# A change to a kernel

A Trainium2 kernel in Tile. Each change is traced through the code before it is run; then its result is given, and at the end why.

## The inputs

From the reference program:

~~~python
D_MODEL = 2048
BATCH = 1
SEQ = 256
DEPTH = 1
NSA_HEADS = 8
NSA_GROUPS = 2
NSA_HPG = NSA_HEADS // NSA_GROUPS
NSA_HD = 128
CMP_LEN = 32
CMP_STRIDE = 16
CMP_HID = 256
SLC_LEN = 64
SLC_TOPK = 16
WINDOW = 512
Q_BLOCK = 128
ML_HEADS = 4
ML_DQK = 128
ML_DV = 256
ML_CHUNK = 64
ML_CONV = 4
D_FF = 5632
FFN_CONV = 3
ALPHA = (2 * DEPTH) ** 0.25
BETA = (8 * DEPTH) ** -0.25
LN_EPS = 1e-5
NEG_INF = -1e30
IN_SIZES = (NSA_HEADS * NSA_HD, 3 * 2 * NSA_GROUPS * NSA_HD, 3 * NSA_HEADS,
            2 * ML_HEADS * ML_DQK, ML_HEADS * ML_DV, 2 * ML_HEADS, ML_HEADS * ML_DV, 2 * D_MODEL)
IN_COLS = (NSA_HEADS * NSA_HD + 3 * 2 * NSA_GROUPS * NSA_HD + 3 * NSA_HEADS
           + 2 * ML_HEADS * ML_DQK + ML_HEADS * ML_DV + 2 * ML_HEADS + ML_HEADS * ML_DV + 2 * D_MODEL)
kernel_name = "nsa_mlstm_convffn_hybrid"
_drawn_inputs = setup_inputs
def setup_inputs(seed: int = 0) -> dict:
    key = jax.random.key(seed)
    ks = jax.random.split(key, 24)
    def nrm(k, shape, scale):
        return jax.random.normal(k, shape, jnp.float32) * scale
    d = D_MODEL
    ml_qk_w = 2 * ML_HEADS * ML_DQK
    f_bias = jnp.linspace(3.0, 6.0, ML_HEADS)[None, :] + nrm(ks[9], (DEPTH, ML_HEADS), 0.1)
    i_bias = nrm(ks[10], (DEPTH, ML_HEADS), 0.1)
    return {
        "x": nrm(ks[0], (BATCH, SEQ, d), 1.0),
        "c": nrm(ks[1], (BATCH, d), 1.0),
        "w_ada": nrm(ks[2], (DEPTH, d, 6 * d), d ** -0.5),
        "b_ada": nrm(ks[3], (DEPTH, 6 * d), 0.01),
        "w_in": nrm(ks[4], (DEPTH, d, IN_COLS), d ** -0.5),
        "cmp_pe": nrm(ks[5], (DEPTH, 2, CMP_LEN, NSA_HD), 0.02),
        "cmp_w1": nrm(ks[6], (DEPTH, 2, CMP_LEN * NSA_HD, CMP_HID), (CMP_LEN * NSA_HD) ** -0.5),
        "cmp_w2": nrm(ks[7], (DEPTH, 2, CMP_HID, NSA_HD), CMP_HID ** -0.5),
        "ml_conv_w": nrm(ks[8], (DEPTH, ML_CONV, ml_qk_w), ML_CONV ** -0.5),
        "ml_conv_b": nrm(ks[11], (DEPTH, ml_qk_w), 0.01),
        "ml_gate_b": jnp.concatenate([i_bias, f_bias], axis=-1),
        "ml_norm_g": 1.0 + nrm(ks[12], (DEPTH, ML_HEADS * ML_DV), 0.02),
        "w_br_nsa": nrm(ks[13], (DEPTH, NSA_HEADS * NSA_HD, d), (NSA_HEADS * NSA_HD) ** -0.5),
        "w_br_ml": nrm(ks[14], (DEPTH, ML_HEADS * ML_DV, d), (ML_HEADS * ML_DV) ** -0.5),
        "w_o": nrm(ks[15], (DEPTH, d, d), BETA * d ** -0.5),
        "w_up": nrm(ks[16], (DEPTH, d, 2 * D_FF), d ** -0.5),
        "ffn_conv_w": nrm(ks[17], (DEPTH, FFN_CONV, D_FF), FFN_CONV ** -0.5),
        "ffn_conv_b": nrm(ks[18], (DEPTH, D_FF), 0.01),
        "w_down": nrm(ks[19], (DEPTH, D_FF, d), BETA * D_FF ** -0.5),
        "ln_g": 1.0 + nrm(ks[20], (DEPTH, 2, d), 0.02),
        "ln_b": nrm(ks[21], (DEPTH, 2, d), 0.01),
    }
def setup_inputs(seed=0):
    import zlib
    import numpy as np
    out = dict(_drawn_inputs(seed))
    spreads = {}
    factors = {'b_ada': 6.782,
     'cmp_pe': 198.59,
     'ml_conv_b': 23.334,
     'ml_norm_g': 92.963,
     'ffn_conv_b': 22.893,
     'ln_b': 3.865}
    for name, (base, spread) in spreads.items():
        noise = np.random.default_rng([zlib.crc32(name.encode()), seed]).standard_normal(out[name].shape)
        drawn = base * np.exp(spread * noise) if base else spread * noise
        out[name] = __import__('jax').numpy.asarray(drawn.astype(out[name].dtype))
    for name, factor in factors.items():
        out[name] = (out[name] * factor).astype(out[name].dtype)
    return out
~~~

## The kernel

This version passes the check below. Parts that the changes do not touch are left out, as marked.

~~~python
from contextlib import ExitStack
import concourse.bass as bass
import concourse.tile as tile
from concourse import mybir
from concourse._compat import with_exitstack
F32 = mybir.dt.float32
F32R = mybir.dt.float32r
AF = mybir.ActivationFunctionType
ALU = mybir.AluOpType
AX = mybir.AxisListType
PSUM = bass.MemoryType.PSUM
P = 128
S = 256
D = 2048
KD = D // P
H, G, HPG, HD = 8, 2, 4, 128
NCMP = 15
CMP_LEN, CMP_STRIDE = 32, 16
MH, MDV = 4, 256
DFF = 5632
KF = DFF // P
ALPHA = 2 ** 0.25
EPS = 1e-5
NEG = -1e30
# ... lines 25 to 34 stand in the diff
    nc = tc.nc
    dbg = dbg or {}
    def dump(name, ap):
        if name in dbg:
            nc.sync.dma_start(dbg[name], ap)
    p0 = ctx.enter_context(tc.tile_pool(name="p0", bufs=1))
    wp = ctx.enter_context(tc.tile_pool(name="wp", bufs=1))
    psm = ctx.enter_context(tc.tile_pool(name="psm", bufs=4, space=PSUM))
    psa = ctx.enter_context(tc.tile_pool(name="psa", bufs=4, space=PSUM))
    cst = p0.tile([P, C_N], F32, name="cst")
    prm = p0.tile([P, R_N], F32, name="prm")
    nc.sync.dma_start(prm, d["prm"])
    nc.sync.dma_start(cst, d["cst"])
# ... lines 48 to 53 stand in the diff
    def t2(shape, name, dt=F32):
        return p0.tile(shape, dt, name=name, tag="t2", bufs=7)
    def bank(pool, name, dt=F32):
# ... lines 57 to 73 stand in the diff
        mm(ps, a, xt[:, k, 1, :], False, False)
        mm(ps, b, xt[:, k, 0, :], False, stop)
    def mm_a(ps, xt, k, t, wh, wl, start, stop):
        xh, xl = xt[:, k, 0, t * P:(t + 1) * P], xt[:, k, 1, t * P:(t + 1) * P]
        mm(ps, xh, wh, start, False)
        mm(ps, xh, wl, False, False)
        mm(ps, xl, wh, False, stop)
# ... lines 81 to 90 left out
    cs = p0.tile([P, KD], F32, name="cs")
    nc.scalar.activation(cs, prm[:, R_C:R_C + KD], AF.Silu)
    modc = p0.tile([P, 6, KD], F32, name="modc")
    def ada_partial(u):
        acc = [p0.tile([P, 512], F32, name="acc%d" % i, tag="acc%d" % i) for i in range(2)]
        for i in range(8):
            t = load(d["w_ada"][u * 8 + i])
            for j in range(2):
                sc = cs[:, 2 * i + j:2 * i + j + 1]
                w = t[:, j * 512:(j + 1) * 512]
                if i == 0:
                    nc.vector.tensor_scalar(acc[j], w, sc, None, op0=ALU.mult)
                else:
                    nc.vector.scalar_tensor_tensor(acc[j], w, sc, acc[j], op0=ALU.mult, op1=ALU.add)
# ... lines 105 to 119 stand in the diff
                                 prm[:, R_BADA + c0:R_BADA + c0 + 2])
        nc.vector.tensor_scalar(modc[:, m_sc, 2 * p:2 * p + 2], modc[:, m_sc, 2 * p:2 * p + 2],
                                1.0, None, op0=ALU.add)
        yield
    def ada_rows(u, dst, col, c):
        for r in ada_partial(u):
            if r is None:
                yield
        acc = r
        bt = t2([P, 512], "badar")
        nc.sync.dma_start(bt, d["b_ada"][0:1, col:col + 512].to_broadcast([P, 512]))
        ps = bank(psa, "ps_adar")
        for j in range(2):
            mm(ps, ones, acc[j], j == 0, j == 1)
        nc.vector.tensor_add(dst[:, c * 512:(c + 1) * 512], ps, bt)
        yield
    def run_all(g):
        for _ in g:
            pass
    class Ticker:
        def __init__(self):
            self.q, self.credit = [], 0.0
        def add(self, g):
            self.q.append(g)
        def tick(self, n):
            self.credit += n
            while self.credit >= 1 and self.q:
                self.credit -= 1
                try:
                    next(self.q[0])
                except StopIteration:
                    self.q.pop(0)
                    self.credit += 1
        def drain(self):
            while self.q:
                run_all(self.q.pop(0))
            self.credit = 0.0
    tk = Ticker()
    gst = ExitStack()
    pg = gst.enter_context(tc.tile_pool(name="pg", bufs=1))
    hT = p0.tile([P, KD, 2, S], F32R, name="hT", tag="hT")
    nT = pg.tile([P, KD, S], F32, name="nT", tag="u16")
    xt = p0.tile([P, 2, D], F32, name="xt", tag="t16")
    for t in range(2):
        nc.sync.dma_start(xt[:, t, :], d["x"][t * P:(t + 1) * P, :])
    def ln_stats(src, nm):
        st = p0.tile([P, 4, 6], F32, name="st_" + nm, tag="st", bufs=2)
# ... lines 167 to 172 stand in the diff
        rstd(mv[:, 1:2], mv[:, 2:3], 1, nm)
# ... lines 174 to 181 stand in the diff
            for t in range(2):
# ... lines 183 to 197 stand in the diff
    identr = pa.tile([P, P], F32R, name="identr")
    maskr = pa.tile([P, P], F32R, name="maskr")
    nc.vector.tensor_copy(identr, ident)
    nc.vector.tensor_copy(maskr, msk)
# ... lines 202 to 209 stand in the diff
        if i < 4:
            return KT[:, i - 2].rearrange("p t w k -> p w t k"), "kt"
        if i < 8:
# ... lines 213 to 228 stand in the diff
                    ps = bank(psm, "ps_b")
                for k in range(kn):
                    mm_b(ps[:, (b % 2) * S:(b % 2 + 1) * S], wh, wl, bb * kn + k, hT, k0 + k,
                         k == 0, k == kn - 1)
                if b % 2 == 1:
                    dst, kind = dest_b(b // 2)
                    src = (ps.rearrange("p (w t k) -> p w t k", w=2, t=2) if kind
                           else ps.rearrange("p (a b) -> p a b", a=2))
                    if gi == 0:
# ... lines 238 to 248 stand in the diff
                        mm_a(pss[t][:, :AW], hT, k, t, wh[:, i * AW:(i + 1) * AW],
                             wl[:, i * AW:(i + 1) * AW], k == k0, k == k0 + kn - 1)
            for t in range(2):
                dst = projA[:, t, c * AW:(c + 1) * AW]
                if gi == 0:
# ... lines 254 to 338 stand in the diff
    gb = pa.tile([P, 8], F32, name="gb")
    nc.sync.dma_start(gb, d["ml_gate_b"][0:1, :].to_broadcast([P, 8]))
    gif = pa.tile([P, 2, 8], F32, name="gif")
    nc.vector.tensor_tensor(gif, projA[:, :, A_IF:A_IF + 8], gb[:, None, :].to_broadcast([P, 2, 8]),
                            op=ALU.add)
    sm = pa.tile([P, 8, 2, 4], F32, name="sm")
# ... lines 345 to 348 left out
    nc.scalar.activation(lf, lf, AF.Ln, bias=1.0)
    nc.vector.tensor_sub(lf, mn, lf)
    ps = bank(psa, "ps_F")
    mm(ps[:, 0:4], upper, lf[:, 0, :], True, True)
    mm(ps[:, 4:8], ones, lf[:, 0, :], True, False)
    mm(ps[:, 4:8], upper, lf[:, 1, :], False, True)
    nc.vector.tensor_copy(fc, ps[:, :8].rearrange("p (a b) -> p a b", a=2))
    nc.vector.tensor_sub(uc, gif[:, :, 0:4], fc)
    ps = bank(psa, "ps_uT")
    for t in range(2):
# ... lines 359 to 365 stand in the diff
        nc.tensor.transpose(ps[:, t * 4:(t + 1) * 4], mT[:, t * P:(t + 1) * P], ident[:4, :4])
# ... lines 367 to 373 stand in the diff
        for h in range(H):
            mm(ps[:, (t * H + h) * 16:(t * H + h + 1) * 16], accQ[:, h, t * P:(t + 1) * P],
               kcT[:, h // HPG, :], True, True)
    cadd = cst[:, C_CADD:C_CADD + 32].rearrange("p (t n) -> p t n", t=2)
    c01 = cst[:, C_C01:C_C01 + 32].rearrange("p (t n) -> p t n", t=2)
    nc.vector.tensor_tensor(Pc, ps[:, :256].rearrange("p (t h n) -> p t h n", t=2, h=H),
                            cadd[:, :, None, :].to_broadcast([P, 2, H, 16]), op=ALU.add)
# ... lines 381 to 383 left out
    nc.scalar.activation(Pf, Pf, AF.Exp, scale=SCALE)
# ... lines 385 to 395 left out
    def nsa_probs(g, t):
        Pt = []
        l8 = pa.tile([P, 4, 2], F32, name="l8", tag="l8", bufs=2)
        nm = pa.tile([P, 4, 2], F32, name="nm", tag="nm", bufs=2)
        mr = maskr[:, None, :]
        for b in range(2 if t == 0 else 4):
# ... lines 402 to 421 left out
            if t == 0:
                for i in range(2):
                    for w in range(2):
                        nc.scalar.activation(pt[:, i, w, :], src[:, i, w, :], AF.Exp,
                                             bias=nm[:, 2 * b + i, w:w + 1], scale=SCALE,
                                             accum_out=l8[:, 2 * b + i, w:w + 1])
            else:
                for w in range(2):
                    nc.scalar.activation(pt[:, :, w, :], src[:, :, w, :], AF.Exp,
                                         bias=nm[:, b, w:w + 1], scale=SCALE,
# ... lines 432 to 441 left out
    def nsa_out(g, t, Pt):
        psy = bank(psa, "ps_y")
        first = True
        for tt in range(t + 1):
            for w in range(2):
# ... lines 447 to 454 left out
                first = False
        ps = bank(psa, "ps_cT")
        for hh in range(HPG):
            nc.tensor.transpose(ps[:16, hh * P:(hh + 1) * P], Pc[:, t, g * HPG + hh, :], ident)
        pT = t2([P, 512], "pT")
        evac(pT[:16], ps[:16])
        mm(psy, vcm[:, g, :], pT[:16], False, True)
        src = psy.rearrange("p (h k) -> p h k", h=HPG)
# ... lines 463 to 472 stand in the diff
        for c0, cn, t0 in ((0, 256, 0), (256, 128, 128)):
            mm(ps[:, c0:c0 + cn], ident[0:4, h:h + 1].to_broadcast([4, P]), nT4[:, t0:t0 + cn], True, False)
            mm(ps[:, c0:c0 + P], maskr, identr, False, True)
        W = t2([P, 384], "W%d" % h)
# ... lines 477 to 484 stand in the diff
        pn = bank(psa, "ps_n")
        pd = bank(psa, "ps_d")
        v = lambda t: projA[:, t, A_MV + h * MDV:A_MV + (h + 1) * MDV]
        mm(pn[:, 0:256], W[:, 0:P], v(0), True, True)
        mm(pn[:, 256:512], W[:, P:2 * P], v(0), True, False)
        mm(pn[:, 256:512], W[:, 2 * P:3 * P], v(1), False, True)
# ... lines 491 to 514 left out
    def ml_out(h):
        ps = bank(psa, "ps_yT")
# ... lines 517 to 520 left out
        src = ps.rearrange("p (c s) -> p c s", c=2)
        hi = y_mlT[:, 2 * h:2 * h + 2, 0, :]
        nc.scalar.copy(hi, src)
        nc.vector.tensor_sub(y_mlT[:, 2 * h:2 * h + 2, 1, :], src, hi)
    Ws = []
    for h in range(MH):
# ... lines 527 to 532 stand in the diff
    ml_norm()
    for g in range(G):
        for t in range(2):
            Pt = nsa_probs(g, t)
            fill(1)
            nsa_out(g, t, Pt)
            if t == 0:
                for h in range(2 * g, 2 * g + 2):
                    ml_out(h)
    fill(NG0)
    dump("y_nsaT", y_nsaT.bitcast(F32))
    dump("y_mlT", y_mlT.bitcast(F32))
    ast.close()
    mst = ExitStack()
    pm = mst.enter_context(tc.tile_pool(name="pm", bufs=1))
    g1 = pm.tile([P, D], F32, name="g1")
    for c in range(4):
        tk.add(ada_rows(8 + c, g1, 2 * D + c * 512, c))
    mgT = pm.tile([P, KD, 2, S], F32R, name="mgT")
    nc.scalar.activation(gates0, gates0, AF.Sigmoid)
    for j in range(KD):
        if j < NG0:
# ... lines 555 to 616 stand in the diff
    for c in range(4):
        n2 = pm.tile([P, 2, 512], F32, name="n2", tag="n2", bufs=2)
        for t in range(2):
            nc.scalar.activation(n2[:, t, :], xz[:, t, c * 512:(c + 1) * 512], AF.Identity,
                                 bias=mv2[t][:, 1:2], scale=mv2[t][:, 2:3])
        for pp in range(2):
            ps = bank(psa, "ps_n2")
            for i in range(2):
                for t in range(2):
# ... lines 626 to 673 stand in the diff
    return a.transpose(3, 0, 2, 1, 4)
def _pack_a(w, cw):
    import numpy as np
    K, N = w.shape
    a = w.reshape(K // (2 * P), 2, P, N // cw, cw).transpose(3, 0, 2, 1, 4)
    return np.ascontiguousarray(a).reshape(N // cw * (K // (2 * P)), P, 2 * cw)
def pack(inputs):
# ... lines 681 to 686 left out
    c[:, C_ID:C_ID + P] = np.eye(P)
    c[:, C_U:C_U + P] = i[:, None] <= i[None, :]
    c[:, C_ONE:C_ONE + P] = 1.0
    c[:, C_MASK:C_MASK + P] = np.where(i[None, :] > i[:, None], NEG, 0.0)
    n = np.arange(16)
    for t in range(2):
# ... lines 693 to 698 stand in the diff
    q[:, R_BADA:R_BADA + 96] = f["b_ada"][0].reshape(96, P).T
    q[:, R_CW:R_CW + 32] = f["ml_conv_w"][0].reshape(4, 8, P).transpose(2, 1, 0).reshape(P, 32)
    q[:, R_CB:R_CB + 8] = f["ml_conv_b"][0].reshape(8, P).T
    q[:, R_FW:R_FW + 3 * KF] = f["ffn_conv_w"][0].reshape(3, KF, P).transpose(2, 1, 0).reshape(P, 3 * KF)
    q[:, R_FB:R_FB + KF] = f["ffn_conv_b"][0].reshape(KF, P).T
    q[:, R_PE:R_PE + 64] = f["cmp_pe"][0].transpose(2, 0, 1).reshape(P, 64)
# ... lines 705 to 723 left out
    kv = lambda br, k, g: w[:, 1024 + ((br * 2 + k) * 2 + g) * P:1024 + ((br * 2 + k) * 2 + g + 1) * P]
# ... lines 725 to 730 left out
    for prs in GROUPS:
        rows = slice(prs[0] * 2 * P, (prs[-1] + 1) * 2 * P)
        kn = 2 * len(prs)
        nb = 8 // kn
        a = _pack_b(bc[rows], kn).reshape(NBLK // nb, nb, P, kn * P)
        tb.append(a.transpose(0, 2, 1, 3).reshape(NBLK // nb, P, 1024))
        ta.append(_pack_a(ac[rows], AW))
    r["w_in_b"] = np.concatenate(tb)
    r["w_in_a"] = np.concatenate(ta)
    mg = np.stack([_pack_b(w[:, 5664:7712], 8), _pack_b(w[:, 7712:], 8)], 1)
# ... lines 741 to 752 stand in the diff
    import numpy as _np
    import concourse.bacc as _bacc
    import concourse.tile as _tile
    from concourse import mybir as _mybir
    from concourse.bass_utils import run_bass_kernel_spmd as _run
    nc = _bacc.Bacc("TRN2", target_bir_lowering=False, num_devices=1)
# ... lines 759 to 768 left out
~~~

## The check

Each version is built for the chip and then run in the instruction-level simulator with its race detector on. The run must end, and the outputs must be finite and agree with the reference within bounds. A version can fail by a data race, a semaphore race, a deadlock, NaN or inf, wrong values, a read of memory that it has not written, or a refusal by the build. The simulator fills memory that was never written with NaN and refuses most reads of bytes that still belong to an earlier tile. Tile gives a tile its slot at its first write; tiles of one tag take their slots in the order in which the code first writes them, while other ready work may be reordered; a deadlock over slots is found when the kernel is built. The race detector takes semaphore waits and drains, with what follows from them, as order. Queue order serves between TensorE's matmuls and transposes, except in the row-tile case below; on another engine it does not order a compute instruction's write after an earlier compute instruction's read, whatever the distance. It also counts as data races, when nothing orders them, two engines on one PSUM bank and 32-partition quadrant, reads included; two matmuls from different row tiles of one tiling mode into one bank and quadrant; and two Pool instructions in which different Q7 cores both read or both write the same 16 partitions, the cores being counted from each operand's start partition. A wait on an engine's compute instruction covers its earlier compute instructions. Most reads of SBUF or PSUM bytes last written under another tensor's name are refused, padding included.

## Change 1, to the kernel above

~~~diff
--- before.py
+++ after.py
@@ -25,10 +25,14 @@
 SCALE = HD ** -0.5
 GROUPS = [[0], [1], [2, 3], [4, 5], [6, 7]]
 NBLK = 24
+NDOWN = 3 * 11 + 2 * 6
+WB = (5, 4, 4)
+NG0 = 6
+PE_UNITS = (0, 2, 4, 6)
 ACOLS = 2592
 AW = 432
 A_IF, A_V, A_MV, A_MO = 24, 32, 544, 1568
-C_ID, C_U, C_ONE, C_MASK, C_CADD, C_C01, C_N = 0, 128, 256, 384, 512, 544, 576
+C_ID, C_U, C_ONE, C_MASK, C_CADD, C_C01, C_SEL, C_N = 0, 128, 256, 384, 512, 544, 576, 608
 (R_C, R_BADA, R_CW, R_CB, R_FW, R_FB, R_PE, R_N) = (0, 16, 112, 144, 152, 284, 328, 392)
 @with_exitstack
 def build(ctx: ExitStack, tc: tile.TileContext, d, out, dbg=None):
@@ -48,6 +52,8 @@
     ident = cst[:, C_ID:C_ID + P]
     upper = cst[:, C_U:C_U + P]
     ones = cst[:, C_ONE:C_ONE + P]
+    sel4 = cst[:, C_SEL:C_SEL + 32]
+    qsel = cst[:, C_SEL:C_SEL + 1]
     msk = cst[:, C_MASK:C_MASK + P]
     def mm(o, lhsT, rhs, start, stop):
         nc.tensor.matmul(o, lhsT, rhs, start=start, stop=stop)
@@ -57,17 +63,23 @@
         return pool.tile([P, 512], dt, name=name, tag="b")
     def load(src):
         n = src.shape[-1]
-        t = wp.tile([P, 1024], F32, name="w", tag="w", bufs=4)
+        t = wp.tile([P, 1024], F32, name="w", tag="w", bufs=WB[0])
         nc.sync.dma_start(t[:, :n], src)
         return t
     def load_split(src):
         n = src.shape[-1]
         t = load(src)
-        wh = wp.tile([P, 1024], F32R, name="wh", tag="wh", bufs=3)
-        wl = wp.tile([P, 1024], F32R, name="wl", tag="wl", bufs=3)
+        wh = wp.tile([P, 1024], F32R, name="wh", tag="wh", bufs=WB[1])
+        wl = wp.tile([P, 1024], F32R, name="wl", tag="wl", bufs=WB[2])
         nc.scalar.copy(wh[:, :n], t[:, :n])
         nc.vector.tensor_sub(wl[:, :n], t[:, :n], wh[:, :n])
         return wh, wl
+    def split_into(t, hi, lo):
+        nc.scalar.copy(hi, t)
+        nc.vector.tensor_sub(lo, t, hi)
+    def mm_c(ps, wh, wl, i, xt, k, start, stop):
+        mm(ps, wh[:, i * P:(i + 1) * P], xt[:, k].rearrange("p a b -> p (a b)"), start, False)
+        mm(ps[:, 0:S], wl[:, i * P:(i + 1) * P], xt[:, k, 0, :], False, stop)
     def mm_b(ps, wh, wl, i, xt, k, start, stop):
         a, b = wh[:, i * P:(i + 1) * P], wl[:, i * P:(i + 1) * P]
         mm(ps, a, xt[:, k, 0, :], start, False)
@@ -105,15 +117,33 @@
             if i < 7:
                 yield
         yield acc
+    def ada_pe(u):
+        ps = bank(psa, "ps_adp")
+        for i in range(8):
+            t = load(d["w_ada"][u * 8 + i])
+            for j in range(2):
+                k = 2 * i + j
+                q = 32 * (k % 4)
+                mm(ps[q:q + 32, :], cs[:, k:k + 1].to_broadcast([P, 32]), t[:, j * 512:(j + 1) * 512],
+                   k < 4, k >= 12)
+            if i < 7:
+                yield
+        acc = t2([P, 512], "adp")
+        nc.scalar.copy(acc, ps)
+        yield acc
     def ada_cols(u, m_sh, m_sc, p):
-        for r in ada_partial(u):
+        pe = u in PE_UNITS
+        for r in (ada_pe if pe else ada_partial)(u):
             if r is None:
                 yield
         acc = r
         ps = bank(psa, "ps_ada")
         for b in range(4):
-            for j in range(2):
-                mm(ps[:, b:b + 1], acc[j][:, b * P:(b + 1) * P], ones[:, 0:1], j == 0, j == 1)
+            if pe:
+                mm(ps[:, b:b + 1], acc[:, b * P:(b + 1) * P], qsel, True, True)
+            else:
+                for j in range(2):
+                    mm(ps[:, b:b + 1], acc[j][:, b * P:(b + 1) * P], ones[:, 0:1], j == 0, j == 1)
         for i, m in ((0, m_sh), (1, m_sc)):
             c0 = m * KD + 2 * p
             nc.vector.tensor_add(modc[:, m, 2 * p:2 * p + 2], ps[:, 2 * i:2 * i + 2],
@@ -167,6 +197,8 @@
         for c in range(4):
             nc.vector.bn_stats(st[:, c, :], src[:, c * 512:(c + 1) * 512])
         return ln_aggr(st, nm)
+    def nmr(mv):
+        nc.vector.tensor_scalar(mv[:, 1:2], mv[:, 0:1], mv[:, 2:3], -1.0, op0=ALU.mult, op1=ALU.mult)
     def ln_aggr(st, nm):
         mv = p0.tile([P, 3], F32, name="mv_" + nm, tag="mv", bufs=4)
         nc.vector.bn_aggr(mv[:, 0:2], st)
@@ -174,8 +206,8 @@
         return mv
     for t in range(2):
         mv = ln_stats(xt[:, t, :], "x%d" % t)
-        nc.vector.tensor_scalar(xt[:, t, :], xt[:, t, :], mv[:, 0:1], mv[:, 2:3],
-                                op0=ALU.subtract, op1=ALU.mult)
+        nmr(mv)
+        nc.scalar.activation(xt[:, t, :], xt[:, t, :], AF.Identity, bias=mv[:, 1:2], scale=mv[:, 2:3])
     for p in range(8):
         ps = bank(psa, "ps_nT")
         for i in range(2):
@@ -183,15 +215,18 @@
                 nc.tensor.transpose(ps[:, (2 * i + t) * P:(2 * i + t + 1) * P],
                                     xt[:, t, (2 * p + i) * P:(2 * p + i + 1) * P], ident)
         nc.scalar.copy(nT[:, 2 * p:2 * p + 2, :], ps.rearrange("p (a b) -> p a b", a=2))
-    def modulate(dst, src_of, m_sh, m_sc, p, nm):
+    def modulate(dst, src_of, m_sh, m_sc, p, act):
         tmp = t2([P, 2, S], "hm")
         for i in range(2):
             k = 2 * p + i
-            nc.vector.tensor_scalar(tmp[:, i, :], src_of(i), modc[:, m_sc, k:k + 1],
-                                    modc[:, m_sh, k:k + 1], op0=ALU.mult, op1=ALU.add)
+            if i == 0 and not act:
+                nc.vector.tensor_scalar(tmp[:, i, :], src_of(i), modc[:, m_sc, k:k + 1],
+                                        modc[:, m_sh, k:k + 1], op0=ALU.mult, op1=ALU.add)
+            else:
+                nc.scalar.activation(tmp[:, i, :], src_of(i), AF.Identity, bias=modc[:, m_sh, k:k + 1],
+                                     scale=modc[:, m_sc, k:k + 1])
         nc.scalar.copy(dst[:, 2 * p:2 * p + 2, 0, :], tmp)
         nc.vector.tensor_sub(dst[:, 2 * p:2 * p + 2, 1, :], tmp, dst[:, 2 * p:2 * p + 2, 0, :])
-    NG0 = 8
     gates0 = pg.tile([P, NG0, 512], F32, name="gates0")
     ast = ExitStack()
     pa = ast.enter_context(tc.tile_pool(name="pa", bufs=1))
@@ -202,8 +237,61 @@
     accC = pa.tile([P, 4, S], F32, name="accC", tag="c4")
     KT = pa.tile([P, G, 2, 2, P], F32, name="KT")
     accQ = pa.tile([P, H, S], F32, name="accQ")
-    accM = pa.tile([P, 8, S], F32, name="accM", tag="m8", bufs=2)
+    accM = pa.tile([P, 8, S], F32, name="accM", tag="m8")
     projA = pa.tile([P, 2, ACOLS], F32, name="projA")
+    def conv():
+        for b in range(8):
+            cw = lambda j: prm[:, R_CW + 4 * b + j:R_CW + 4 * b + j + 1]
+            y = t2([P, S], "cvt")
+            nc.scalar.activation(y, accM[:, b, :], AF.Identity, bias=prm[:, R_CB + b:R_CB + b + 1],
+                                 scale=cw(3))
+            for j in (2, 1, 0):
+                sh = 3 - j
+                nc.vector.scalar_tensor_tensor(y[:, sh:], accM[:, b, :S - sh], cw(j), y[:, sh:],
+                                               op0=ALU.mult, op1=ALU.add)
+            nc.scalar.activation(accM[:, b, :], y, AF.Silu)
+    kcT = pa.tile([P, 2, 16], F32, name="kcT")
+    vcm = pa.tile([16, 2, P], F32, name="vcm")
+    def compress():
+        gTs = []
+        w2t = pa.tile([P, 2, 2, P], F32, name="w2t")
+        nc.sync.dma_start(w2t, d["cmp_w2"].rearrange("p (a b c) -> p a b c", a=2, b=2))
+        for kv in range(2):
+            xe = pa.tile([P, 32, 2, 16], F32, name="xe", tag="xe")
+            nc.vector.memset(xe, 0.0)
+            ch = accC[:, 2 * kv:2 * kv + 2, :].rearrange("p g (n q) -> p q g n", q=16)
+            for a in range(2):
+                pe = prm[:, R_PE + 32 * kv + 16 * a:R_PE + 32 * kv + 16 * a + 16]
+                for g in range(2):
+                    nc.vector.tensor_tensor(xe[:, 16 * a:16 * a + 16, g, 0:NCMP],
+                                            ch[:, :, g, a:a + NCMP],
+                                            pe[:, :, None].to_broadcast([P, 16, NCMP]), op=ALU.add)
+            ps = bank(psa, "ps_hid")
+            for i in range(8):
+                t = load(d["cmp_w1"][kv * 8 + i])
+                for l in range(4):
+                    mm(ps[32 * l:32 * l + 32, :256],
+                       xe[:, 4 * i + l, :, :].rearrange("p g n -> p (g n)"),
+                       t[:, l * 256:(l + 1) * 256], i == 0, i == 7)
+                yield
+            hp = t2([P, 256], "hp")
+            nc.vector.tensor_copy(hp, ps[:, :256])
+            ps = bank(psa, "ps_hs")
+            for ho in range(2):
+                mm(ps[:, ho * 32:(ho + 1) * 32], hp[:, ho * P:(ho + 1) * P], sel4, True, True)
+            gt = pa.tile([P, 2, 32], F32, name="gT%d" % kv)
+            nc.scalar.activation(gt, ps[:, :64].rearrange("p (a b) -> p a b", a=2), AF.Gelu_apprx_tanh)
+            gTs.append(gt)
+        ps = bank(psa, "ps_kc")
+        for ho in range(2):
+            mm(ps[:, :32], w2t[:, 0, ho, :], gTs[0][:, ho, :], ho == 0, ho == 1)
+        nc.vector.tensor_copy(kcT, ps[:, :32].rearrange("p (a b) -> p a b", a=2))
+        ps = bank(psa, "ps_vc")
+        for g in range(2):
+            for ho in range(2):
+                mm(ps[:16, g * P:(g + 1) * P], gTs[1][:, ho, g * 16:(g + 1) * 16], w2t[:, 1, ho, :],
+                   ho == 0, ho == 1)
+        nc.vector.tensor_copy(vcm, ps[:16, :2 * P].rearrange("p (a b) -> p a b", a=2))
     def dest_b(i):
         if i < 2:
             return accC[:, 2 * i:2 * i + 2, :], None
@@ -213,16 +301,24 @@
             return accQ[:, 2 * i - 8:2 * i - 6, :], None
         return accM[:, 2 * i - 16:2 * i - 14, :], None
     tb = ta = 0
+    def ada_mod(p):
+        yield from ada_cols(p, 0, 1, p)
+        modulate(hT, lambda i: nT[:, 2 * p + i, :], 0, 1, p, True)
+    for p in GROUPS[0]:
+        run_all(ada_mod(p))
     for gi, prs in enumerate(GROUPS):
-        for p in prs:
-            run_all(ada_cols(p, 0, 1, p))
-            modulate(hT, lambda i: nT[:, 2 * p + i, :], 0, 1, p, "h%d" % p)
+        nxt = GROUPS[gi + 1] if gi + 1 < len(GROUPS) else []
+        if nxt:
+            for p in nxt:
+                tk.add(ada_mod(p))
+        rate = 8.8 * len(nxt) / (12 * len(prs)) if nxt else 0.9
         kn = 2 * len(prs)
         k0 = 2 * prs[0]
         nb = 8 // kn
         for b0 in range(0, NBLK, nb):
             wh, wl = load_split(d["w_in_b"][tb])
             tb += 1
+            tk.tick(rate)
             for bb in range(nb):
                 b = b0 + bb
                 if b % 2 == 0:
@@ -238,11 +334,18 @@
                         nc.scalar.copy(dst, src)
                     else:
                         nc.vector.tensor_add(dst, src, dst)
+                    if not nxt and b == 3:
+                        tk.add(compress())
+                        for p in range(8):
+                            tk.add(ada_cols(12 + p, 3, 4, p))
+                    if not nxt and b == NBLK - 1:
+                        conv()
         for c in range(6):
             pss = [bank(psm, "ps_a%d" % t) for t in range(2)]
             for pi in range(len(prs)):
                 wh, wl = load_split(d["w_in_a"][ta])
                 ta += 1
+                tk.tick(rate)
                 for i in range(2):
                     k = k0 + 2 * pi + i
                     for t in range(2):
@@ -254,85 +357,45 @@
                     nc.scalar.copy(dst, pss[t][:, :AW])
                 else:
                     nc.vector.tensor_add(dst, pss[t][:, :AW], dst)
+        if nxt:
+            tk.drain()
     dump("hT", hT.bitcast(F32))
     dump("accC", accC)
     dump("accQ", accQ)
     dump("projA", projA)
-    for p in range(8):
-        tk.add(ada_cols(12 + p, 3, 4, p))
+    def wide(w, i0, kt, xt, rate, nm):
+        r = []
+        for b in range(2):
+            ps = bank(psm, "ps_" + nm)
+            for hf in range(kt):
+                wh, wl = load_split(w[i0 + b * kt + hf])
+                for k in range(8):
+                    mm_c(ps, wh, wl, k, xt[b], hf * 8 + k, hf == 0 and k == 0,
+                         hf == kt - 1 and k == 7)
+                tk.tick(rate)
+            r.append(ps)
+        return r
+    def narrow(dst, pss):
+        for b, ps in enumerate(pss):
+            nc.scalar.copy(dst[:, b * S:(b + 1) * S], ps[:, S:])
+            nc.vector.tensor_add(dst[:, b * S:(b + 1) * S], ps[:, :S], dst[:, b * S:(b + 1) * S])
     def merge_pair(j, dst, rate):
-        ps = bank(psm, "ps_mg")
-        for b in range(2):
-            for hf in range(2):
-                wh, wl = load_split(d["w_mg"][j * 4 + b * 2 + hf])
-                for k in range(8):
-                    mm_b(ps[:, b * S:(b + 1) * S], wh, wl, k, hT, hf * 8 + k,
-                         hf == 0 and k == 0, hf == 1 and k == 7)
-                tk.tick(rate)
-        return ps
+        narrow(dst, wide(d["w_mg"], j * 4, 2, (hT, hT), rate, "mg"))
     fill_state = [0]
     def fill(n):
         for _ in range(n):
             j = fill_state[0]
             if j < NG0:
-                nc.scalar.copy(gates0[:, j, :], merge_pair(j, None, 0.9))
+                merge_pair(j, gates0[:, j, :], 0.8)
                 fill_state[0] += 1
     y_nsaT = pg.tile([P, H, 2, S], F32R, name="y_nsaT", tag="u16")
     y_mlT = p0.tile([P, 8, 2, S], F32R, name="y_mlT", tag="t16")
-    cv = pa.tile([P, 8, S], F32, name="cv", tag="m8", bufs=2)
-    for b in range(8):
-        cw = lambda j: prm[:, R_CW + 4 * b + j:R_CW + 4 * b + j + 1]
-        nc.scalar.activation(cv[:, b, :], accM[:, b, :], AF.Identity,
-                             bias=prm[:, R_CB + b:R_CB + b + 1], scale=cw(3))
-        for j in (2, 1, 0):
-            sh = 3 - j
-            nc.vector.scalar_tensor_tensor(cv[:, b, sh:], accM[:, b, :S - sh], cw(j), cv[:, b, sh:],
-                                           op0=ALU.mult, op1=ALU.add)
-    gTs = []
-    w2t = t2([P, 2, 2, P], "w2t")
-    nc.sync.dma_start(w2t, d["cmp_w2"].rearrange("p (a b c) -> p a b c", a=2, b=2))
-    for kv in range(2):
-        xe = pa.tile([P, 32, 2, 16], F32, name="xe", tag="xe")
-        nc.vector.memset(xe, 0.0)
-        ch = accC[:, 2 * kv:2 * kv + 2, :].rearrange("p g (n q) -> p q g n", q=16)
-        for a in range(2):
-            pe = prm[:, R_PE + 32 * kv + 16 * a:R_PE + 32 * kv + 16 * a + 16]
-            for g in range(2):
-                nc.vector.tensor_tensor(xe[:, 16 * a:16 * a + 16, g, 0:NCMP], ch[:, :, g, a:a + NCMP],
-                                        pe[:, :, None].to_broadcast([P, 16, NCMP]), op=ALU.add)
-        ps = bank(psa, "ps_hid")
-        for ho in range(2):
-            for i in range(4):
-                t = load(d["cmp_w1"][kv * 8 + ho * 4 + i])
-                for l in range(8):
-                    mm(ps[:, ho * 32:(ho + 1) * 32], t[:, l * P:(l + 1) * P],
-                       xe[:, 8 * i + l, :, :].rearrange("p g n -> p (g n)"),
-                       i == 0 and l == 0, i == 3 and l == 7)
-        gt = pa.tile([P, 2, 32], F32, name="gT%d" % kv)
-        nc.scalar.activation(gt, ps[:, :64].rearrange("p (a b) -> p a b", a=2), AF.Gelu_apprx_tanh)
-        gTs.append(gt)
-        fill(1)
-    nc.scalar.activation(cv, cv, AF.Silu)
-    dump("cv", cv)
-    kcT = pa.tile([P, 2, 16], F32, name="kcT")
-    vcm = pa.tile([16, 2, P], F32, name="vcm")
-    ps = bank(psa, "ps_kc")
-    for ho in range(2):
-        mm(ps[:, :32], w2t[:, 0, ho, :], gTs[0][:, ho, :], ho == 0, ho == 1)
-    nc.vector.tensor_copy(kcT, ps[:, :32].rearrange("p (a b) -> p a b", a=2))
-    ps = bank(psa, "ps_vc")
-    for g in range(2):
-        for ho in range(2):
-            mm(ps[:16, g * P:(g + 1) * P], gTs[1][:, ho, g * 16:(g + 1) * 16], w2t[:, 1, ho, :],
-               ho == 0, ho == 1)
-    nc.vector.tensor_copy(vcm, ps[:16, :2 * P].rearrange("p (a b) -> p a b", a=2))
-    dump("kcT", kcT)
-    dump("vcm", vcm)
+    misc = pa.tile([P, 4, S], F32, name="misc", tag="c4")
     gsig = pa.tile([P, 2, 24], F32, name="gsig")
     nc.scalar.activation(gsig, projA[:, :, 0:24], AF.Sigmoid)
     so = projA[:, :, A_MO:A_MO + 1024]
     nc.scalar.activation(so, so, AF.Sigmoid)
-    ngr = pa.tile([P, 1024], F32, name="ngr", tag="c4")
+    ngr = pa.tile([P, 1024], F32, name="ngr", tag="xe")
     nc.sync.dma_start(ngr, d["ml_norm_g"][0:1, :].to_broadcast([P, 1024]))
     for t in range(2):
         nc.vector.tensor_mul(so[:, t, :], so[:, t, :], ngr)
@@ -359,7 +422,7 @@
         nc.tensor.transpose(ps[:4, t * P:(t + 1) * P], uc[:, t, :], ident)
     uT = t2([4, S], "uT")
     nc.vector.tensor_copy(uT, ps[:4, :S])
-    mT = pa.tile([4, S], F32, name="mT")
+    mT = misc[0:4, 0, :]
     nc.vector.tensor_tensor_scan(mT, uT, uT, 0.0, op0=ALU.max, op1=ALU.max)
     ps = bank(psa, "ps_mc")
     for t in range(2):
@@ -367,7 +430,7 @@
     nc.vector.tensor_add(mc, fc, ps[:, :8].rearrange("p (a b) -> p a b", a=2))
     nc.scalar.activation(em, mc, AF.Exp, scale=-1.0)
     dump("mc", mc)
-    Pc = pa.tile([P, 2, H, 16], F32, name="Pc")
+    Pc = misc[:, 2, :].rearrange("p (t h n) -> p t h n", t=2, h=H)
     sc8 = pa.tile([P, 3, 16], F32, name="sc8")
     ps = bank(psa, "ps_sc")
     for t in range(2):
@@ -463,10 +526,9 @@
         hi = y_nsaT[:, g * HPG:(g + 1) * HPG, 0, t * P:(t + 1) * P]
         nc.scalar.copy(hi, src)
         nc.vector.tensor_sub(y_nsaT[:, g * HPG:(g + 1) * HPG, 1, t * P:(t + 1) * P], src, hi)
-    num = pa.tile([P, MH, 2, MDV], F32, name="num", tag="m8", bufs=2)
     stm = pa.tile([P, MH, 2, 6], F32, name="stm")
     mvm = pa.tile([P, MH, 2, 2], F32, name="mvm")
-    nT4 = pa.tile([4, S], F32, name="nT4")
+    nT4 = misc[0:4, 1, :]
     nc.vector.tensor_scalar(nT4, mT, -1.0, None, op0=ALU.mult)
     def ml_weights(h):
         ps = bank(psa, "ps_w")
@@ -477,8 +539,8 @@
         nc.scalar.activation(W[:, :256], ps[:, :256], AF.Exp, bias=uc[:, 0, h:h + 1])
         nc.scalar.activation(W[:, 256:384], ps[:, 256:384], AF.Exp, bias=uc[:, 1, h:h + 1])
         ps = bank(psa, "ps_S")
-        mm(ps[:, 0:256], cv[:, 4 + h, 0:P], cv[:, h, :], True, True)
-        mm(ps[:, 256:384], cv[:, 4 + h, P:S], cv[:, h, P:S], True, True)
+        mm(ps[:, 0:256], accM[:, 4 + h, 0:P], accM[:, h, :], True, True)
+        mm(ps[:, 256:384], accM[:, 4 + h, P:S], accM[:, h, P:S], True, True)
         nc.vector.scalar_tensor_tensor(W, ps[:, :384], SCALE, W, op0=ALU.mult, op1=ALU.mult)
         return W
     def ml_num(h, W):
@@ -527,6 +589,7 @@
         Ws.append(ml_weights(h))
         if h == 1:
             fill(1)
+    num = pa.tile([P, MH, 2, MDV], F32, name="num", tag="m8")
     for h in range(MH):
         ml_num(h, Ws[h])
     fill(1)
@@ -555,62 +618,105 @@
             gt = gates0[:, j, :]
         else:
             gt = t2([P, 512], "gt")
-            nc.scalar.activation(gt, merge_pair(j, None, 0.75), AF.Sigmoid)
-        ps = bank(psm, "ps_br")
-        for b, y in ((0, y_nsaT), (1, y_mlT)):
-            wh, wl = load_split(d["w_br"][j * 2 + b])
-            for k in range(8):
-                mm_b(ps[:, b * S:(b + 1) * S], wh, wl, k, y, k, k == 0, k == 7)
-            tk.tick(0.75)
+            merge_pair(j, gt, 0.55)
+            nc.scalar.activation(gt, gt, AF.Sigmoid)
         tmp = t2([P, 512], "mt")
-        nc.vector.tensor_mul(tmp, ps, gt)
+        narrow(tmp, wide(d["w_br"], j * 2, 1, (y_nsaT, y_mlT), 0.55, "br"))
+        nc.vector.tensor_mul(tmp, tmp, gt)
         nc.vector.tensor_add(tmp[:, :S], tmp[:, :S], tmp[:, S:])
         nc.scalar.copy(mgT[:, j, 0, :], tmp[:, :S])
         nc.vector.tensor_sub(mgT[:, j, 1, :], tmp[:, :S], mgT[:, j, 0, :])
     dump("mgT", mgT.bitcast(F32))
     xz = p0.tile([P, 2, D], F32, name="xz", tag="t16")
-    for t in range(2):
-        nc.sync.dma_start(xz[:, t, :], d["x"][t * P:(t + 1) * P, :])
     lnr = pg.tile([P, 2, D], F32, name="lnr", tag="u16")
-    nc.sync.dma_start(lnr[:, 0, :], d["ln_g"][0:1, :].to_broadcast([P, D]))
-    nc.sync.dma_start(lnr[:, 1, :], d["ln_b"][0:1, :].to_broadcast([P, D]))
-    def proj_rows(xT, kn, w, grow, st, rate, nm):
-        for c in range(4):
+    def load_x():
+        for t in range(2):
+            nc.sync.dma_start(xz[:, t, :], d["x"][t * P:(t + 1) * P, :])
+    def load_ln(dst, i):
+        nc.sync.dma_start(dst[:, 0, :], d["ln_g"][i:i + 1, :].to_broadcast([P, D]))
+        nc.sync.dma_start(dst[:, 1, :], d["ln_b"][i:i + 1, :].to_broadcast([P, D]))
+    def residual(ps, t, c0, cn, grow, first, st):
+        tmp = t2([P, 512], "zt")[:, :cn]
+        z = xz[:, t, c0:c0 + cn]
+        nc.vector.tensor_mul(tmp, ps[:, :cn], grow[:, c0:c0 + cn])
+        if first:
+            nc.vector.scalar_tensor_tensor(z, z, ALPHA, tmp, op0=ALU.mult, op1=ALU.add)
+        else:
+            nc.vector.tensor_add(z, z, tmp)
+        if st is not None:
+            for c in range(c0, c0 + cn, 256):
+                nc.vector.bn_stats(st[t][:, c // 256, :], xz[:, t, c:c + 256])
+    def proj_rows(xT, kn, w, base, grow, first, st, hold, rate, nm, hooks=()):
+        n = 0
+        hooks = dict(hooks)
+        for c in range(3):
             pss = [bank(psm, "ps_%s%d" % (nm, t)) for t in range(2)]
             for i in range(kn // 2):
-                wh, wl = load_split(w[c * (kn // 2) + i])
+                wh, wl = load_split(w[base + n])
+                n += 1
                 for j in range(2):
                     k = 2 * i + j
                     for t in range(2):
                         mm_a(pss[t], xT, k, t, wh[:, j * 512:(j + 1) * 512],
                              wl[:, j * 512:(j + 1) * 512], k == 0, k == kn - 1)
                 tk.tick(rate)
-            if c == 3:
-                tk.drain()
+                if n in hooks:
+                    hooks[n]()
             for t in range(2):
-                cs_ = slice(c * 512, (c + 1) * 512)
-                tmp = t2([P, 512], "zt")
-                nc.vector.tensor_mul(tmp, pss[t], grow[:, cs_])
-                nc.vector.scalar_tensor_tensor(xz[:, t, cs_], xz[:, t, cs_], ALPHA, tmp,
-                                               op0=ALU.mult, op1=ALU.add)
-                nc.vector.bn_stats(st[t][:, c, :], xz[:, t, cs_])
+                residual(pss[t], t, c * 512, 512, grow, first, st)
+        for c in range(2):
+            c0 = 1536 + 256 * c
+            pss = [bank(psm, "ps_%s%d" % (nm, t)) for t in range(2)]
+            held = []
+            for k0 in range(0, kn, 4):
+                m = min(4, kn - k0)
+                if hold and c == 1:
+                    t_ = load(w[base + n])
+                    wh, wl = hold(k0, m)
+                    v = t_[:, :m * 256].rearrange("p (k n) -> p k n", k=m)
+                    split_into(v, wh, wl)
+                else:
+                    wh, wl = load_split(w[base + n])
+                    wh, wl = (x[:, :m * 256].rearrange("p (k n) -> p k n", k=m) for x in (wh, wl))
+                n += 1
+                tk.tick(rate)
+                if hold and c == 1:
+                    held.append((k0, m, wh, wl))
+                for j in range(m):
+                    k = k0 + j
+                    for t in range(1 if hold and c == 1 else 2):
+                        mm_a(pss[t][:, :256], xT, k, t, wh[:, j], wl[:, j], k == 0, k == kn - 1)
+            if hold and c == 1:
+                residual(pss[0], 0, c0, 256, grow, first, st)
+                for k0, m, wh, wl in held:
+                    for j in range(m):
+                        k = k0 + j
+                        mm_a(pss[1][:, :256], xT, k, 1, wh[:, j], wl[:, j], k == 0, k == kn - 1)
+                yield
+                residual(pss[1], 1, c0, 256, grow, first, st)
+            else:
+                for t in range(2):
+                    residual(pss[t], t, c0, 256, grow, first, st)
+        yield
     def affine(mv, t, c, lg, lb):
         z = xz[:, t, c * 512:(c + 1) * 512]
         nc.vector.scalar_tensor_tensor(z, z, mv[:, 0:1], lg[:, c * 512:(c + 1) * 512],
                                        op0=ALU.subtract, op1=ALU.mult)
         nc.vector.scalar_tensor_tensor(z, z, mv[:, 2:3], lb[:, c * 512:(c + 1) * 512],
                                        op0=ALU.mult, op1=ALU.add)
-    st = [p0.tile([P, 4, 6], F32, name="st1_%d" % t) for t in range(2)]
-    proj_rows(mgT, KD, d["w_o"], g1, st, 0.75, "o")
+    st = [p0.tile([P, 8, 6], F32, name="st1_%d" % t) for t in range(2)]
+    hold1 = p0.tile([P, KD, 2, 256], F32R, name="hold1", tag="hT")
     mv2 = []
-    for t in range(2):
+    for t, _ in enumerate(proj_rows(
+            mgT, KD, d["w_o"], 0, g1, True, st, lambda k, m: (hold1[:, k:k + m, 0], hold1[:, k:k + m, 1]),
+            0.4, "o", ((4, load_x), (12, lambda: load_ln(lnr, 0)), (22, tk.drain)))):
         mv = ln_aggr(st[t], "z%d" % t)
         st2 = p0.tile([P, 4, 6], F32, name="st2_%d" % t)
         for c in range(4):
             affine(mv, t, c, lnr[:, 0, :], lnr[:, 1, :])
             nc.vector.bn_stats(st2[:, c, :], xz[:, t, c * 512:(c + 1) * 512])
         m = ln_aggr(st2, "n%d" % t)
-        nc.vector.tensor_scalar(m[:, 1:2], m[:, 0:1], m[:, 2:3], -1.0, op0=ALU.mult, op1=ALU.mult)
+        nmr(m)
         mv2.append(m)
     dump("x1", xz)
     h2T = p0.tile([P, KD, 2, S], F32R, name="h2T", tag="hT")
@@ -626,48 +732,62 @@
                     b = 2 * pp + i
                     nc.tensor.transpose(ps[:, (2 * i + t) * P:(2 * i + t + 1) * P],
                                         n2[:, t, b * P:(b + 1) * P], ident)
-            modulate(h2T, lambda i: ps[:, i * S:(i + 1) * S], 3, 4, 2 * c + pp, "g%d%d" % (c, pp))
+            modulate(h2T, lambda i: ps[:, i * S:(i + 1) * S], 3, 4, 2 * c + pp, False)
     dump("h2T", h2T.bitcast(F32))
     mst.close()
     gst.close()
     pf = ctx.enter_context(tc.tile_pool(name="pf", bufs=1))
-    uTt = pf.tile([P, KF, 2, S], F32R, name="uTt")
+    KH = KF // 2
+    uTt = pf.tile([P, KH, 2, S], F32R, name="uTt")
     g2 = pf.tile([P, D], F32, name="g2")
+    lnr2 = pf.tile([P, 2, D], F32, name="lnr2")
+    hold2 = pf.tile([P, KH - KD, 2, 256], F32R, name="hold2")
     for c in range(4):
         tk.add(ada_rows(20 + c, g2, 5 * D + c * 512, c))
-    for j in range(KF):
-        ps = bank(psm, "ps_up")
-        for b in range(2):
-            for hf in range(2):
-                wh, wl = load_split(d["w_up"][j * 4 + b * 2 + hf])
-                for k in range(8):
-                    mm_b(ps[:, b * S:(b + 1) * S], wh, wl, k, h2T, hf * 8 + k,
-                         hf == 0 and k == 0, hf == 1 and k == 7)
-                tk.tick(0.25)
+    def up(j):
+        ag = t2([P, 512], "ag")
+        narrow(ag, wide(d["w_up"], j * 4, 2, (h2T, h2T), 0.4, "up"))
         fw = lambda i: prm[:, R_FW + 3 * j + i:R_FW + 3 * j + i + 1]
         av = t2([P, S], "av")
-        nc.scalar.activation(av, ps[:, :S], AF.Identity, bias=prm[:, R_FB + j:R_FB + j + 1], scale=fw(2))
+        nc.scalar.activation(av, ag[:, :S], AF.Identity, bias=prm[:, R_FB + j:R_FB + j + 1], scale=fw(2))
         for i in (1, 0):
             sh = 2 - i
-            nc.vector.scalar_tensor_tensor(av[:, sh:], ps[:, :S - sh], fw(i), av[:, sh:],
+            nc.vector.scalar_tensor_tensor(av[:, sh:], ag[:, :S - sh], fw(i), av[:, sh:],
                                            op0=ALU.mult, op1=ALU.add)
         nc.scalar.activation(av, av, AF.Silu)
-        nc.vector.tensor_mul(av, av, ps[:, S:])
-        nc.scalar.copy(uTt[:, j, 0, :], av)
-        nc.vector.tensor_sub(uTt[:, j, 1, :], av, uTt[:, j, 0, :])
+        nc.vector.tensor_mul(av, av, ag[:, S:])
+        u = uTt[:, j % KH]
+        nc.scalar.copy(u[:, 0, :], av)
+        nc.vector.tensor_sub(u[:, 1, :], av, u[:, 0, :])
+    for j in range(KH):
+        up(j)
     tk.drain()
-    dump("uTt", uTt.bitcast(F32))
-    lnr2 = p0.tile([P, 2, D], F32, name="lnr2", tag="hT")
-    nc.sync.dma_start(lnr2[:, 0, :], d["ln_g"][1:2, :].to_broadcast([P, D]))
-    nc.sync.dma_start(lnr2[:, 1, :], d["ln_b"][1:2, :].to_broadcast([P, D]))
-    st3 = [p0.tile([P, 4, 6], F32, name="st3_%d" % t) for t in range(2)]
-    proj_rows(uTt, KF, d["w_down"], g2, st3, 0, "d")
-    for t in range(2):
+    load_ln(lnr2, 1)
+    for _ in proj_rows(uTt, KH, d["w_down"], 0, g2, True, None, None, 0, "d"):
+        pass
+    for j in range(KH, KF):
+        up(j)
+    st3 = [p0.tile([P, 8, 6], F32, name="st3_%d" % t) for t in range(2)]
+    hold3 = p0.tile([P, KD, 2, 256], F32R, name="hold3", tag="hT")
+    def hold(k, m):
+        h = hold3[:, k:k + m] if k < KD else hold2[:, k - KD:k - KD + m]
+        return h[:, :, 0], h[:, :, 1]
+    for t, _ in enumerate(proj_rows(uTt, KH, d["w_down"], NDOWN, g2, False, st3, hold, 0, "d")):
         mv = ln_aggr(st3[t], "o%d" % t)
         for c in range(4):
             affine(mv, t, c, lnr2[:, 0, :], lnr2[:, 1, :])
             nc.sync.dma_start(out[t * P:(t + 1) * P, c * 512:(c + 1) * 512],
                               xz[:, t, c * 512:(c + 1) * 512])
+def _pack_rows(w):
+    import numpy as np
+    K = w.shape[0]
+    r = [_pack_a(w[:, :1536], 512)]
+    kp = -(-K // 512) * 512
+    t = np.zeros((kp, 512), w.dtype)
+    t[:K] = w[:, 1536:]
+    t = t.reshape(kp // 512, 4, P, 2, 256).transpose(3, 0, 2, 1, 4)
+    r.append(np.ascontiguousarray(t).reshape(-1, P, 1024))
+    return np.concatenate(r)
 def _pack_b(w, kn):
     K, N = w.shape
     a = w.reshape(K // (P * kn), kn, P, N // P, P)
@@ -693,6 +813,7 @@
         ok = (CMP_STRIDE * n[None, :] + CMP_LEN - 1 <= (t * P + i)[:, None]) & (n[None, :] < NCMP)
         c[:, C_CADD + 16 * t:C_CADD + 16 * t + 16] = np.where(ok, 0.0, NEG)
         c[:, C_C01 + 16 * t:C_C01 + 16 * t + 16] = ok
+    c[:, C_SEL:C_SEL + 32] = (i % 32)[:, None] == np.arange(32)[None, :]
     r["cst"] = c
     q = np.zeros((P, R_N), np.float32)
     q[:, R_C:R_C + KD] = f["c"][0].reshape(KD, P).T
@@ -741,12 +862,13 @@
     r["w_mg"] = mg.reshape(64, P, 1024)
     br = np.stack([_pack_b(f["w_br_nsa"][0], 8)[:, 0], _pack_b(f["w_br_ml"][0], 8)[:, 0]], 1)
     r["w_br"] = br.reshape(32, P, 1024)
-    r["w_o"] = _pack_a(f["w_o"][0], 512)
+    r["w_o"] = _pack_rows(f["w_o"][0])
     up = f["w_up"][0]
     r["w_up"] = np.stack([_pack_b(up[:, :DFF], 8), _pack_b(up[:, DFF:], 8)], 1).reshape(KF * 4, P, 1024)
-    r["w_down"] = _pack_a(f["w_down"][0], 512)
-    w1 = f["cmp_w1"][0].reshape(2, 4, 8, P, 2, P)
-    r["cmp_w1"] = w1.transpose(0, 4, 1, 3, 2, 5).reshape(16, P, 1024)
+    dn = f["w_down"][0]
+    r["w_down"] = np.concatenate([_pack_rows(dn[:DFF // 2]), _pack_rows(dn[DFF // 2:])])
+    w1 = f["cmp_w1"][0].reshape(2, 8, 4, P, 256)
+    r["cmp_w1"] = w1.transpose(0, 1, 3, 2, 4).reshape(16, P, 1024)
     r["cmp_w2"] = f["cmp_w2"][0].reshape(2, 2, P, P).transpose(2, 0, 1, 3).reshape(P, 512)
     return {k: np.ascontiguousarray(v) for k, v in r.items()}
 def kernel(**inputs):
~~~

### Trace

1. Hunks in order.
 - Constants: NDOWN=45, WB=(5,4,4), NG0=6, PE_UNITS, and `C_SEL` with 32 more columns of `cst`.
 - `sel4`/`qsel` views, larger `w`/`wh`/`wl` rings, `split_into`, and `mm_c` (one 512-wide matmul plus one 256-wide).
 - `ada_pe`: a psa bank filled by four 32-partition column tiles, then a t2 tile `adp`.
 - `nmr`; LayerNorm and `modulate` partly on ScalarE.
 - `conv` and `compress` become functions, with `accM` convolved in place; `kcT`, `vcm` and `w2t` sit in pa.
 - The group loop feeds `ada_mod` through the Ticker.
 - `wide`/`narrow`/`merge_pair` replace `mm_b`; tick rates become 0.8 and 0.55.
 - `misc` (tag c4) holds mT, nT4 and Pc; `ngr` moves to tag xe; `num` moves to tag m8 with one slot.
 - `proj_rows` becomes a generator with hooks and held weights (hold1/2/3); `up` runs in halves of 22; packing follows.

2. Can `ada_pe` lose a partial sum? k runs 0..15 and q = 32*(k%4). k=0..3 start quadrants 0, 32, 64, 96, and k=12..15 stop them. Per the Trainium skill's PSUM page, a starting matmul clears only the bank × quadrants it writes, so the k=1 start leaves quadrant 0 alone. All four use K=128, so they differ only in column tile. `scalar.copy(acc, ps)` reads 128×512, all written. `qsel` is 1 at rows 0, 32, 64, 96, and the 32 rows of a quadrant are equal, so the dot product gives the full sum. Closed.

3. Does `compress` index correctly? The packed `reshape(2, 8, 4, P, 256)` with `transpose(0, 1, 3, 2, 4)` puts position 4i+l at `t[:, l*256:...]`, matching `xe[:, 4*i+l]`. Four quadrants accumulate over i=0..7, and `sel4` adds rows congruent mod 32. `hp` reads `ps[:, :256]`, written on all partitions. It is added at b==3, after accC[:, 0:2] and accC[:, 2:4] got their last add. Closed.

4. Is `kcT` written before `ps_sc` reads it? The last group [6,7] has kn=4, nb=2: 12 B ticks and 6*2=12 A ticks at 0.9, so 21.6 credits from 0 after `drain`. While the queue is empty the credit is kept. `compress` yields 16 times; its 17th `next` runs the tail and is refunded. It needs 16 credits plus one in hand, and 21.6 covers that. Closed, with 5.6 left over.

5. Slot reuse. `accM` ends with ml_weights for h=3, and `num` is first written in ml_num. `misc` follows accC, whose readers are all in compress. `ngr` follows both `xe` tiles. hold1, h2T and hold3 are each 16*2*256*4 = 32 KiB, as hT is, and follow the last reads of the one before. In left-out ml lines any use of `cv` cannot be seen. Nothing printed breaks.

6. `mm_c` and `narrow`: columns 0..255 hold wh·xh + wl·xh, columns 256..511 hold wh·xl. `narrow` copies the upper half, then adds the lower. ScalarE and VectorE meet on one bank, but the add reads what the copy wrote, so it waits. Closed.

7. `proj_rows` counts: w_o has 3*8+2*4=32 blocks. w_down has 3*11+2*6=45=NDOWN, and its last block has m=2. hold2 has 6 entries: k0=16 takes 0:4 and k0=20 takes 4:6. bn_stats indices 0..7 are all filled. Yields come twice with hold, matching t=0 and t=1. Closed.

8. Who writes `g1` before its first read? `residual` does `nc.vector.tensor_mul(tmp, ps[:, :cn], grow[:, c0:c0 + cn])`. In w_o, c=0 calls it after n=8, reading g1[:, 0:512]. Only `ada_rows(8 + c, g1, ...)` writes g1, in the last step before its final `yield`, and only as ticks allow. The drain hook is at n=22. So do the ticks reach it by n=8?

9. Demand. `ada_partial` yields seven Nones and then acc; `ada_cols` and `ada_rows` each pass on seven and yield once more: 8 credits per unit, the StopIteration being refunded. Ahead of g1 stand eight `ada_cols(12 + p)`: 64. Column block 0 of g1 is written at credit 72, block 1 at 80, block 2 at 88.

10. Supply.
 - Left from the last group: 5.6.
 - Six fills, each 2*2 ticks at 0.8: 19.2, total 24.8. Further `fill` calls do nothing once `j < NG0` is false.
 - For j=6..15, ten merge_pairs of 4 ticks at 0.55: 22.0, total 46.8.
 - Branch projection, kt=1, 2 ticks for each of 16 j at 0.55: 17.6, total 64.4.
 - w_o up to n=8: 8*0.4=3.2, total 67.6.

 67 credits have been spent when 72 are needed. At n=16 the total is 70.8, against 80 for block 1. The `hooks` entries at 4 and 12 only load x and ln rows; the drain at 22 comes too late for c=0 and c=1.

11. Does the old arithmetic agree with this counting? Before: 8*4*0.9=28.8, plus 8*4*0.75=24, plus 32*0.75=24, is 76.8 before w_o, and 82.8, 88.8, 94.8 after c=0, 1, 2 against 72, 80, 88, with the drain at c=3. So the counting model fits the passing version, and the lower rates break it. A left-out line with a direct `tk.tick` could add credit, but none is printed, and the old margin needed none.

12. Could Tile mend the order? It tracks dependencies from the order traced. The read of g1[:, 0:512] is traced before any write of g1, so no write-to-read edge exists; the later write can only follow the read. g1 is a fresh tile in `pm` with no earlier write at all.

13. g2 for comparison: 22 `up` calls of 4*0.4=1.6 give 35.2 against 32, then `tk.drain()` precedes its use. That one closes.

14. Forecast: the first w_o residual is expected to read g1 before anything has written it, on every schedule, since trace order fixes it. That is a read of unwritten memory. NaN downstream would be another face of the same fault, but the unwritten read comes first.

Verdict before the run: it reads memory that it has not written, or goes out of bounds (chance of passing: 5 in 100).

### Result

The version read memory that it had not written, or went out of bounds.

~~~text
RuntimeError: Attempt to read data for sbuf tensor g1_4521 (id: 590) accessed memory that's potentially conflicting with
  - identr_168 (line 233, id: 20)
  - maskr_169 (line 234, id: 21)
  - accC_172 (line 237, id: 22)
  - misc_3327 (line 393, id: 441)
~~~

## Trying a fix

Steps 8 to 10 already found this fault. The refused read is of `g1_4521`, in the first `residual` of `w_o`; `identr_168`, `maskr_169`, `accC_172` and `misc_3327` are tiles of the closed pool `pa` at conflicting addresses. The repair must finish the `ada_rows` writes before n=8's residual.

~~~diff
--- before.py
+++ after.py
@@ -710,5 +710,5 @@
     for t, _ in enumerate(proj_rows(
             mgT, KD, d["w_o"], 0, g1, True, st, lambda k, m: (hold1[:, k:k + m, 0], hold1[:, k:k + m, 1]),
-            0.4, "o", ((4, load_x), (12, lambda: load_ln(lnr, 0)), (22, tk.drain)))):
+            0.4, "o", ((4, load_x), (8, tk.drain), (12, lambda: load_ln(lnr, 0))))):
         mv = ln_aggr(st[t], "z%d" % t)
         st2 = p0.tile([P, 4, 6], F32, name="st2_%d" % t)
~~~

In `proj_rows` the hook at n=8 runs before the residuals of c=0, so all four column blocks of `g1` and the remaining `modc` units are traced before any read. The drain holds two psm banks while the units use psa, `acc` and t2, whose earlier users come first, so no slot cycle is expected. The reduced rates stay. The risk left is a fault in the held weights or the halved `up` section, which the first fault may have hidden. Chance of passing: 86 in 100.

The patched version passed the check.

The run confirms that tracing the remaining units at n=8 makes the program pass; the patched version was not run on a chip. It cures the fault, since every block of `g1` is now written ahead of its read. The text's "must finish" is too strong: at n=8 only `g1[:, 0:512]` is read. Nor did any `modc` unit remain at n=8: the eight `ada_cols` units take 64 credits, and 67 had been spent, so the drain traces only the rest of the four `ada_rows` units. Given up is the spreading of the queued units over n=9 to 22. Higher tick rates are another place to mend.

## Why change 1 failed

Tile takes write-to-read order from the order in which the code is traced, so a write traced after a read adds no edge that could protect it. Before the change the higher tick rates alone brought each write ahead of its read.

On a chip (not run), the code makes the multiply use leftover bytes, so the result would be wrong. The rule, that most reads of bytes of an earlier tile are refused, comes from the check and the message.

The trace in hindsight. Steps 8 to 10 decided it: `67 credits have been spent when 72 are needed`. Recounted, 67.6 against 72 and 70.8 against 80 hold, and so do the sums of steps 11 and 13. Step 1 is loose, since the group loop still calls `mm_b` and `num` had tag m8 before. Step 5 is loose in saying that the readers of `accC` are all in `compress`: the adds of the group loop read it too, but they are traced before `compress` is queued, so they do not change the slot argument. Step 11 left an unseen `tk.tick` open; the result speaks against one that would have closed the gap, since the read did come before its write. Step 5 left any use of `cv` in left-out lines open. The change removes the only printed definition of `cv`, and the ml functions are called before g1 is made, so a leftover use would have stopped the program before this read, unless a left-out line defines the name. The patched version then passed whole, so the held weights and the halved `up` section hid no second fault that the check can see.

To carry over. When a change alters the tick rates, the number of ticks, the units queued for background generators, or the place of a drain or of a first read, add up the credits in hand at each first read of what those generators write, and compare them with the units queued ahead.
